# A change to a kernel

A Trainium2 kernel in Tile. Each change is traced through the code before it is run; then its result is given, and at the end why.

## The inputs

From the reference program:

~~~python
D_MODEL = 1024
BATCH = 1
SEQ = 256
DEPTH = 2
HEAD_DIM = 64
ROPE_THETA = 10000.0
Q_BLOCK = 128
LN_EPS = 1e-5
A_HEADS = 4
A_KV_RANK = 128
A_IDX_HEADS = 4
A_IDX_DIM = 64
A_TOPK_MAX = 256
B_HEADS = 4
B_BLOCK = 256
B_TOPK_BLOCKS = 3
C_HEADS = 8
C_KV_HEADS = 2
C_WINDOW = 128
N_BRANCH = 3
A_W = A_HEADS * HEAD_DIM
B_W = B_HEADS * HEAD_DIM
C_W = C_HEADS * HEAD_DIM
MIX_W = A_W + B_W + C_W
IN_SIZES = (A_W, A_KV_RANK, A_IDX_HEADS * A_IDX_DIM, A_IDX_DIM, A_IDX_HEADS,
            B_W, B_W, B_W,
            C_W, C_KV_HEADS * HEAD_DIM, C_KV_HEADS * HEAD_DIM,
            N_BRANCH * D_MODEL)
N_IN = sum(IN_SIZES)
N_EXPERTS = 16
N_GROUPS = 4
EXPERTS_PER_GROUP = N_EXPERTS // N_GROUPS
TOP_K = 2
D_EXPERT = 512
DN_ALPHA = (2 * DEPTH) ** 0.25
DN_BETA = (8 * DEPTH) ** -0.25
CHUNK = 64
N_BRANCHES = 3
BRANCH_WIDTH = 512
SB_HEADS = 8
SB_HEAD_DIM = BRANCH_WIDTH // SB_HEADS
CONV_CHANNELS = BRANCH_WIDTH
CONV_WIDTH = 31
GLA_HEADS = 4
GLA_GATE_RANK = 16
def setup_inputs(seed=0):
    out = dict(first_inputs(seed))
    for name, value in second_inputs(seed + 1).items():
        if name != "x":
            out[name + "_2"] = value
    return out
def setup_inputs(seed=0):
    import zlib
    import numpy as np
    out = dict(_drawn_inputs(seed))
    spreads = {}
    factors = {'c_sinks': 4.986, 'conv_ln_b_2': 4.765, 'gla_b_alpha_2': 8.0}
    for name, (base, spread) in spreads.items():
        noise = np.random.default_rng([zlib.crc32(name.encode()), seed]).standard_normal(out[name].shape)
        drawn = base * np.exp(spread * noise) if base else spread * noise
        out[name] = __import__('jax').numpy.asarray(drawn.astype(out[name].dtype))
    for name, factor in factors.items():
        out[name] = (out[name] * factor).astype(out[name].dtype)
    return out
~~~

## The kernel

This version passes the check below. Parts that the changes do not touch are left out, as marked.

~~~python
import concourse.bass as bass
import concourse.tile as tile
from concourse import mybir
F32 = mybir.dt.float32
F32R = mybir.dt.float32r
I32 = mybir.dt.int32
AF = mybir.ActivationFunctionType
OP = mybir.AluOpType
AX = mybir.AxisListType
PSUM = bass.MemoryType.PSUM
P = 128
S = 256
D = 1024
DFF = 2816
UNIT = 2048
RING = 4
RAW = 3
# ... lines 18 to 23 stand in the diff
        self.tc, self.nc, self.a, self.ctx = tc, tc.nc, aps, ctx
        pool = lambda name, **k: ctx.enter_context(tc.tile_pool(name=name, **k))
        self.const = pool("const", bufs=1)
        self.ring = pool("ring", bufs=1)
        self.wk = None
        self.ps = pool("ps", bufs=1, space=PSUM)
        self.units = []
        self.cur = {}
        self.ahead = AHEAD
        self.locks = set()
        self.ev = set()
# ... lines 35 to 40 stand in the diff
        if name in self.a:
            self.nc.sync.dma_start(self.a[name], ap)
# ... lines 43 to 45 left out
    def t(self, tag, shape, dt=F32, bufs=1, pool=None):
        return (pool or self.wk).tile(shape, dt, name=self.uid(tag), tag=tag, bufs=bufs)
    def p(self, tag, bufs, shape=(P, 512)):
        return self.ps.tile(list(shape), F32, name=self.uid(tag), tag=tag, bufs=bufs)
    def add_unit(self, key, nk, nc_, parts):
        self.units.append((key, nk, nc_, parts))
    def add_matrix(self, key, w, rows, c0, c1, nk):
        k = 0
        while k < rows // P:
            n = min(nk, rows // P - k)
            ap = w[k * P:(k + n) * P, c0:c1].rearrange("(k p) c -> p k c", p=P)
            self.add_unit(key, n, c1 - c0, [(0, c1 - c0, ap)])
# ... lines 58 to 73 stand in the diff
        w = nk * ncol
        with self.tc.high_priority(offset=-DEFER):
            self.nc.scalar.copy(h[:, :w], r[:, :w])
# ... lines 77 to 83 stand in the diff
        n = self.nsplit
        if n >= len(self.units):
            return False
        lo = min(self.cur.values())
        hi = max(self.cur.values())
        if n - RING < lo and (force or n < hi + self.ahead):
# ... lines 90 to 93 left out
    def take(self, t, key):
        i = self.cur[t]
        assert self.units[i][0] == key, (self.units[i][0], key)
        while t == 0 and 1 in self.cur and i - self.cur[1] > LAG:
            yield (0, 0.3)
        while i >= self.nsplit:
            if not self.pump(True):
                yield (0, 0.3)
        return self.hl[i]
    def done(self, t):
        self.cur[t] += 1
# ... lines 105 to 126 left out
        mm(out, xh, wh, start=start, stop=False)
        mm(out, xh, wl, start=False, stop=False)
        mm(out, xl, wh, start=False, stop=stop)
    def split_ps(self, h, l, ps, scale=None):
# ... lines 131 to 136 left out
    def transpose_split(self, x, h, l, n, scale=None):
# ... lines 138 to 149 left out
        self.nc.gpsimd.tensor_tensor(r, v, self.mhalf, op=OP.pow)
        return r
    def gain(self, ap, tag="gain"):
        g = self.t(tag, [P, D], bufs=2)
        self.nc.gpsimd.dma_start(g, bass.AP(tensor=ap.tensor, offset=ap.offset, ap=[[0, P], [1, D]]))
        return g
    def lock(self, name):
        while name in self.locks:
# ... lines 158 to 161 left out
    def hp(self):
        return self.tc.high_priority(offset=HP)
# ... lines 164 to 172 left out
    def rms_pre(self, t, x, g):
        nc = self.nc
        with self.hp():
            h = self.t(f"m{t}", [P, D])
            xh = self.t(f"xh{t}", [P, 8, P], F32R)
# ... lines 178 to 183 left out
        nc.scalar.activation(h, x, AF.Square, accum_out=ss[:, :1])
# ... lines 185 to 190 left out
    def rms_post(self, t, x, acc, g, half):
        nc = self.nc
        with self.hp():
            ssa = self.t("st", [P, 4], bufs=16)
            o = []
            sq = self.t(f"m{t}", [P, D])
# ... lines 197 to 206 left out
    def gemm(self, t, key, xh, xl, k0, k1, acc, ncol, kbase=0):
# ... lines 208 to 225 left out
    def ffn(self, t, x, l, which):
        nc = self.nc
        j = 0 if which == 1 else 2
        xh, xl, r, _ = yield from self.rms_pre(t, x, self.gains("norm_pre_2", l, j))
        hh, hl = [], []
        pend = None
        for c, w in self.FT:
            pg = self.p(f"acc{t}", 2)
# ... lines 234 to 239 left out
            sg = self.t(f"wt{t}", [P, 512], bufs=2)
            nc.scalar.activation(sg[:, :w], pg[:, :w], AF.Silu, scale=r)
            pu = self.p(f"acc{t}", 2)
# ... lines 243 to 252 left out
        acc = [self.p(f"acc{t}", 2) for _ in range(2)]
        k = 0
        while k < 22:
            h, lo = yield from self.take(t, "d")
# ... lines 257 to 272 left out
    def slot(self, t, i, n, dt=F32):
        return self.t(f"s{t}_{i}", [P, n, P], dt)
    def gains(self, name, l, j):
        key = (name, l, j)
        if key not in self.gcache:
            self.gcache[key] = self.gain(self.a[name][l, j] if j is not None else self.a[name][l])
        return self.gcache[key]
    def wait(self, *names):
        for n in names:
            while n not in self.ev:
                yield (0, 0.3)
    def setup(self):
# ... lines 285 to 298 stand in the diff
            self.gains("norm_pre_2", l, j)
    M2A = [("a", 1536, 512), ("gg", 2048, 512), ("qk", 2560, 512), ("lr", 4096, 16), ("q", 0, 512),
           ("k", 512, 512), ("v", 1024, 512), ("gv", 3072, 512), ("gr", 3584, 512)]
    def plan_mix2(self, l):
        w = self.a["w_in_2"][l]
        for key, c, n in self.M2A:
            self.add_matrix(key, w, D, c, c + n, 8 if n == 16 else 4)
        for b in (0, 2, 1):
            for n in range(2):
                c = 4112 + b * D + n * 512
                self.add_matrix("gate", w, D, c, c + 512, 4)
                self.add_matrix("br", self.a["w_branch_2"][l, b], 512, n * 512, n * 512 + 512, 4)
        self.add_matrix("wo", self.a["w_out_2"][l], D, 0, D, 2)
# ... lines 312 to 328 left out
        ps = self.p("tp", 2)
# ... lines 330 to 341 left out
    def tok_to_ch(self, dst, src, n, scale=None):
        ps = self.p("tp", 2, (P, 4, P))
# ... lines 344 to 349 left out
    def mix2(self, t, x, l):
        nc = self.nc
        ev = self.ev
        xh, xl, r, rh = yield from self.rms_pre(t, x, self.gains("norm_pre_2", l, 1))
# ... lines 354 to 357 left out
        V = self.m2[t] = {"gv": fl(sl(0)), "sr": fl(sl(1)), "kT": sl(2), "v": fl(sl(3)), "qT": sl(4),
# ... lines 359 to 362 left out
        for key, c, n in self.M2A:
# ... lines 364 to 380 left out
                def f(u=u):
                    self.tok_to_ch(self.m2["uT"][:, :, 30 + t * P:30 + t * P + P], u, 4)
                    ev.add(f"u{l}{t}")
# ... lines 384 to 387 left out
                nc.vector.tensor_scalar(V["gk"], acc[:, 256:], r, None, op0=OP.mult)
# ... lines 389 to 396 left out
                def f(lr=lr):
                    ps = self.p("tp", 2)
                    nc.tensor.transpose(ps[:17, :P], lr[:, :17], self.ident)
                    lrT = self.t(f"lrT{t}", [17, P])
                    nc.vector.tensor_copy(lrT, ps[:17, :P])
                    self.m2[f"lrT{t}"] = lrT
                    ev.add(f"la{l}{t}")
# ... lines 404 to 421 left out
        for i, (name, oi) in enumerate((("sb", "o0"), ("gla", "o1"), ("conv", "o0"))):
            for n in range(2):
                pg = self.p(f"acc{t}", 2)
# ... lines 425 to 428 left out
                oh, ol = V[oi]
# ... lines 430 to 445 left out
        acc = yield from self.gemm2(t, "wo", mh, ml, 8)
        yield from self.rms_post(t, x, acc, self.gains("norm_post_2", l, 1), False)
    def gemm2(self, t, key, xh, xl, nkt):
        acc = [self.p(f"acc{t}", 2) for _ in range(2)]
        k = 0
        while k < nkt:
            h, lo = yield from self.take(t, key)
# ... lines 453 to 470 left out
    def sb(self, t, l):
        nc = self.nc
        yield from self.wait(f"qkv{l}{t}")
        V = [self.m2.get(i) for i in range(2)]
        oh, ol = V[t]["o0"]
# ... lines 476 to 478 left out
        for g in range(2):
# ... lines 480 to 499 left out
            ws = []
# ... lines 501 to 527 left out
    def gla(self, t, l):
        nc = self.nc
        yield from self.wait(f"la{l}{t}")
        V = self.m2[t]
        o = self.m2
        ps = self.p("tp", 2)
# ... lines 534 to 537 left out
        ps = self.p("tp", 2)
# ... lines 539 to 546 left out
        nc.vector.tensor_mul(V["gk"], V["gk"], kd[:, :256])
# ... lines 548 to 560 left out
                    nc.tensor.matmul(pk[c][i * 64:i * 64 + 64, p, :], V["gk"][c * 64:c * 64 + 64, h * 64:h * 64 + 64],
                                     V["gv"][c * 64:c * 64 + 64, h * P:(h + 1) * P], start=True, stop=True)
        st = []
# ... lines 564 to 569 left out
                    nc.vector.scalar_tensor_tensor(s[:, p, :], o["S"][:, p, :], lam[:, p, c:c + 1], pk[c][:, p, :],
                                                   op0=OP.mult, op1=OP.add)
# ... lines 572 to 585 left out
        sq = self.t("glw", [P, 512], bufs=2)
# ... lines 587 to 591 left out
        nc.gpsimd.tensor_tensor(r, ss, self.mhalf.to_broadcast([P, 4]), op=OP.pow)
# ... lines 593 to 597 left out
        oh, ol = V["o1"]
# ... lines 599 to 602 left out
    def conv(self, l):
# ... lines 604 to 606 left out
        y = self.t("cv", [P, 4, S])
        for c in range(4):
            for j in range(31):
                u = o["uT"][:, c, j:j + S]
                w = o["cw"][:, c, j:j + 1]
                if j == 0:
                    nc.vector.tensor_scalar(y[:, c, :], u, w, o["cb"][:, 0, c:c + 1], op0=OP.mult, op1=OP.add)
                else:
                    nc.vector.scalar_tensor_tensor(y[:, c, :], u, w, y[:, c, :], op0=OP.mult, op1=OP.add)
                if j % 2:
                    yield (0, 0.6)
        yield (0, 1.0)
# ... lines 619 to 626 stand in the diff
            nc.scalar.activation(sq, y, AF.Square)
        yield (0, 1.2)
        with self.hp():
# ... lines 630 to 638 stand in the diff
            r = self.p("tp", 2)
            for t in range(2):
                nc.tensor.matmul(r[:, t * P:(t + 1) * P], v[:, 2 + t:3 + t].to_broadcast([P, P]), self.ident,
                                 start=True, stop=True)
            nc.vector.tensor_mul(y, y, r[:, None, :S].to_broadcast([P, 4, S]))
        yield (0, 1.0)
        with self.hp():
            for c in range(4):
                nc.scalar.activation(y[:, c, :], y[:, c, :], AF.Silu, bias=o["cb"][:, 2, c:c + 1], scale=o["cb"][:, 1, c:c + 1])
        yield (0, 1.5)
        for t in range(2):
            yield from self.wait(f"o0free{l}{t}")
            oh, ol = self.m2[t]["o0"]
            with self.hp():
                self.split_ps(oh, ol, y[:, :, t * P:(t + 1) * P])
            self.ev.add(f"conv{l}{t}")
# ... lines 655 to 662 stand in the diff
    def plan2(self, l):
        self.plan_ffn(l, 1)
# ... lines 665 to 680 left out
def consts():
    import numpy as np
    i = np.arange(P)
    low = (i[:, None] < i[None, :]).astype(np.float32)
    same = (i[:, None] // 64 == i[None, :] // 64)
    f = lambda x: np.ascontiguousarray(x, dtype=np.float32)
    return {
        "c_ident": np.eye(P, dtype=np.float32),
        "c_lowT": low,
        "c_negT": f(np.where(low > 0, 0.0, -1e30)),
        "c_ntri": f(-(i[:, None] >= i[None, :]).astype(np.float32)),
# ... lines 692 to 698 stand in the diff
    M1 = [("A", 0, 384), ("I", 384, 324), ("B", 708, 512), ("C", 1220, 512), ("E", 1732, 512)]
    def plan_mix1(self, l):
        w = self.a["w_in"][l]
        for key, c, n in self.M1:
            self.add_matrix(key, w, D, c, c + n, 4)
        for i in range(6):
            c = 2244 + i * 512
            self.add_matrix("gate", w, D, c, c + 512, 4)
        wb = self.a["w_branch"][l]
        self.add_matrix("brA", wb[0:256], 256, 0, D, 2)
        self.add_matrix("brB", wb[256:512], 256, 0, D, 2)
        self.add_matrix("brC", wb[512:1024], 512, 0, D, 2)
        self.add_matrix("wo", self.a["w_o"][l], D, 0, D, 2)
    def consts1(self):
        for n, shape in (("cc", [P, 2, 64]), ("ss", [P, 2, 64]), ("causal", [P, S]), ("window", [P, S])):
# ... lines 714 to 717 left out
        self.nc.gpsimd.dma_start(dst, bass.AP(tensor=ap.tensor, offset=ap.offset, ap=[[0, P], [1, n]]))
# ... lines 719 to 726 left out
        for n, shape in (("kaT", [P, S]), ("ikT", [P, S]), ("bkT", [P, 2, S]), ("ckT", [P, 2, S]),
                         ("va", [P, 2, 64]), ("bv", [P, 2, 256]), ("cv", [P, 2, 128])):
# ... lines 729 to 744 left out
        ps = self.p("tp", 2, (P, 4, P))
        k = 0
        for dst, src, n in parts:
# ... lines 748 to 751 left out
        for dst, src, n in parts:
            self.nc.scalar.copy(dst, ps[:, k:k + n, :] if len(dst.shape) == 3 else ps[:, k, :])
            k += n
    def mix1(self, t, l):
# ... lines 756 to 763 left out
        ot = o[t]
        xh = self.t(f"xh{t}", [P, 8, P], F32R)
# ... lines 766 to 771 left out
        for key, c, n in self.M1:
# ... lines 773 to 783 left out
                def f(w=w):
                    self.tr([(ot["aqT"], w, 2)])
                    ev.add(f"A{l}{t}")
# ... lines 787 to 792 left out
                def f(w=w):
                    self.tr([(ot["iqT"], w, 2), (o["ikT"][:, ks], w[:, 256:384], 1)])
                    ev.add(f"I{l}{t}")
# ... lines 796 to 798 left out
                def f(w=w):
                    self.tr([(ot["bqT"], w[:, :256], 2), (o["bkT"][:, :, ks], w[:, 256:], 2)])
# ... lines 801 to 813 left out
                def f(w=w, w2=w2):
                    self.tr([(ot["cqT"][:, 2:4, :], w, 2), (o["ckT"][:, 0, ks], w[:, 256:384], 1),
                             (o["ckT"][:, 1, ks], w2, 1)])
                    ev.add(f"C{l}{t}")
# ... lines 818 to 828 left out
        for i, (b, c0, n) in enumerate((("A", 0, 2), ("B", 2, 2), ("C", 4, 4))):
            yield from self.wait(f"o{b}{l}{t}")
            acc = yield from self.gemm2(t, "br" + b, ot["oh"][:, c0:c0 + n, :], ot["ol"][:, c0:c0 + n, :], n)
            for j in range(2):
                ms = m[:, j * 512:j * 512 + 512]
                g = ot["gates"][:, 2 * i + j, :]
                if i == 0:
                    nc.vector.scalar_tensor_tensor(ms, g, 1.0, acc[j], op0=OP.add, op1=OP.mult)
                else:
                    nc.vector.scalar_tensor_tensor(g, g, 1.0, acc[j], op0=OP.add, op1=OP.mult)
                    nc.vector.tensor_add(ms, ms, g)
        yield (0, 1.5)
        mh = self.t(f"xh{t}", [P, 8, P], F32R)
# ... lines 842 to 844 left out
        if t == 0:
            yield from self.wait(f"oC{l}1")
            o["gb"] = [self.gain(self.a["ln1_" + n][l], "pr") for n in "gb"]
# ... lines 848 to 873 stand in the diff
            for j in range(2):
                h = 2 * j + i
                self.nc.tensor.matmul(banks[i][:, j, :nk], q(h), k(h), start=True, stop=True)
        return banks
    def attend(self, t, banks, mask, sink, v, oh, ol):
        nc = self.nc
        nk = P * (t + 1)
        p = self.t("pr", [P, 4, S], bufs=2)
        mx = self.t("st", [P, 4], bufs=16)
        for h in range(4):
            nc.vector.tensor_tensor_reduce(out=p[:, h, :nk], in0=banks[h % 2][:, h // 2, :nk], in1=mask, scale=0.125,
                                           scalar=-1e30 if sink is None else sink[:, h:h + 1],
                                           op0=OP.add, op1=OP.max, accum_out=mx[:, h:h + 1])
        nm = self.t("st", [P, 4], bufs=16)
        nc.vector.tensor_scalar_mul(nm, mx, -1.0)
        sm = self.t("st", [P, 4], bufs=16)
# ... lines 890 to 922 left out
    def att1(self, t, l):
# ... lines 924 to 928 left out
        ot = o[t]
        nk = P * (t + 1)
        ks = slice(t * P, t * P + P)
        half = lambda h: slice((h % 2) * 64, (h % 2) * 64 + 64)
        ps = self.p("tp", 2)
# ... lines 934 to 937 left out
        ps = self.p("tp", 2)
# ... lines 939 to 961 left out
        for i in range(8):
            m8 = self.t(f"m8{t}", [P, 8], bufs=2)
# ... lines 964 to 985 left out
        for g in range(2):
            yield from self.lock("att")
            banks = self.scores(4, lambda h: ot["cqT"][half(h), 2 * g + h // 2, :],
                                lambda h: o["ckT"][half(h), (h + g) % 2, :nk], nk)
            yield (1.0 * (t + 1), 0.3)
            yield from self.attend(t, banks, self.window[:, S - nk:], o["sink"][:, 4 * g:4 * g + 4],
                                   lambda h, kt: o["cv"][:, kt, g * 64:g * 64 + 64],
                                   ot["oh"][:, 4 + 2 * g:6 + 2 * g, :], ot["ol"][:, 4 + 2 * g:6 + 2 * g, :])
            self.unlock("att")
        self.ev.add(f"oC{l}{t}")
        yield (0, 0)
    def load_consts(self, *names):
        for n, shape in names:
            c = self.t("k" + n, shape)
# ... lines 1000 to 1006 stand in the diff
        nc = self.nc
        self.one = self.t("one", [P, 1], pool=self.const)
        nc.vector.memset(self.one, 1.0)
        self.rb = self.t("rb", [P, 16], pool=self.const)
        self.bcast(self.rb, self.a["router_b"], 16)
        self.rk = [self.t(f"rk{t}", [P, 16], pool=self.const) for t in range(2)]
        self.comb = [self.t(f"comb{t}", [P, 16], pool=self.const) for t in range(2)]
        self.msk = [self.t(f"msk{t}", [P, 16], pool=self.const) for t in range(2)]
        self.ovf = [self.t(f"ovf{t}", [P, 1], pool=self.const) for t in range(2)]
        self.flag = self.t("flag", [1, 1], I32, pool=self.const)
    def plan_moe(self, l):
        g, u, d = (self.a["moe_w_" + n][l] for n in ("gate", "up", "down"))
        dn = lambda e, h: self.add_matrix("dn", d[e], 512, h * 512, h * 512 + 512, 4)
        for e in range(17):
            if e < 16:
                self.add_matrix("mg", g[e], D, 0, 512, 4)
            if e:
                dn(e - 1, 0)
            if e < 16:
                self.add_matrix("mu", u[e], D, 0, 512, 4)
            if e:
                dn(e - 1, 1)
    def route(self, t, l):
# ... lines 1030 to 1121 stand in the diff
            ps = self.p("tp", 2, (P, 2, 4, 64))
# ... lines 1123 to 1250 stand in the diff
                for j in range(4):
                    c = (4 * k + j) * P
                    nc.tensor.transpose(ps[:, j, :], x[:, c:c + P], self.ident)
                v.tensor_copy(xT[:, 4 * k:4 * k + 4, t * P:(t + 1) * P], ps)
        ws = []
        for t in range(2):
            w = self.t(f"rov{t}", [P, 2, 16])
            v.tensor_scalar(w[:, 0, :], self.rk[t], 64.0 - 1000.0, None, op0=OP.is_ge)
            v.tensor_tensor(w[:, 1, :], w[:, 0, :], self.comb[t], op=OP.mult)
            ws.append(w)
        for e in range(16):
            wt = []
            for n in ("gate", "up"):
# ... lines 1264 to 1270 stand in the diff
                    for k in range(8):
                        nc.tensor.matmul(ps, xT[:, k, t * P:(t + 1) * P], w[:, k, :], start=k == 0, stop=k == 7)
                h = self.t("y", [P, 512], bufs=2)
                nc.scalar.activation(h, pg, AF.Silu)
                v.tensor_mul(h, h, pu)
                ps = self.p("tp", 2, (P, 4, P))
                for j in range(4):
                    nc.tensor.transpose(ps[:, j, :], h[:, j * P:(j + 1) * P], self.ident)
                v.tensor_copy(hT[:, t], ps)
            w = self.t("XE", [P, 4, D], bufs=2)
            nc.sync.dma_start(w, self.a["moe_w_down"][l, e].rearrange("(k p) f -> p k f", p=P))
            for t in range(2):
                for j in range(2):
                    s = slice(j * 512, j * 512 + 512)
                    ps = self.p("tp", 2)
                    for k in range(4):
# ... lines 1287 to 1295 stand in the diff
        self.setup()
        self.consts_moe()
# ... lines 1298 to 1300 left out
        for l in range(2):
            with self.tc.tile_pool(name=f"mix{l}", bufs=1, reuse_waits="tile") as self.wk:
                self.consts1()
# ... lines 1304 to 1311 stand in the diff
            self.consts2()
            self.drive(self.threads2(out=out))
# ... lines 1314 to 1325 stand in the diff
    i = np.arange(P)
    j = np.arange(S)
    inv = 1.0 / (10000.0 ** (np.arange(0, 64, 2, dtype=np.float32) / np.float32(64)))
    ang = (np.arange(S, dtype=np.float32)[:, None] * inv[None, :].astype(np.float32)).astype(np.float32)
    cos, sin = np.cos(ang), np.sin(ang)
    f = lambda x: np.ascontiguousarray(x, dtype=np.float32)
    two = lambda a, b: f(np.concatenate([a, b], 1).reshape(2, P, 64).transpose(1, 0, 2))
    q = i[:, None] + P
    ok = j[None, :] <= q
    return {
        "c_cc": two(cos, cos),
        "c_ss": two(-sin, sin),
        "c_causal": f(np.where(ok, 0.0, -1e30)),
# ... lines 1339 to 1364 left out
~~~

## The check

Each version is built for the chip and then run in the instruction-level simulator with its race detector on. The run must end, and the outputs must be finite and agree with the reference within bounds. A version can fail by a data race, a semaphore race, a deadlock, NaN or inf, wrong values, a read of memory that it has not written, or a refusal by the build. The simulator fills memory that was never written with NaN and refuses most reads of bytes that still belong to an earlier tile. Tile gives a tile its slot at its first write; tiles of one tag take their slots in the order in which the code first writes them, while other ready work may be reordered; a deadlock over slots is found when the kernel is built.

## Change 1, to the kernel above

~~~diff
--- before.py
+++ after.py
@@ -18,6 +18,7 @@
 AHEAD = 2
 LAG = 1
 HP = 100
+EXTRA = 4
 DEFER = 0
 class Net:
     def __init__(self, tc, ctx, aps):
@@ -35,6 +36,8 @@
         self.nraw = 0
         self.nsplit = 0
         self.raw = {}
+        self.phase = (0, 0)
+        self.out = [0, 0]
         self.hl = {}
         self.n = 0
     def dbg(self, name, ap):
@@ -58,16 +61,15 @@
             k += n
     def _dma(self, n):
         key, nk, ncol, parts = self.units[n]
-        r = self.t("raw", [P, UNIT], F32, bufs=RAW, pool=self.ring)
+        r = self.t("raw2", [P, UNIT], F32, bufs=EXTRA) if self.extra(n) else self.t("raw", [P, UNIT], F32, bufs=RAW, pool=self.ring)
+        self.out[self.extra(n)] += 1
         v = r[:, :nk * ncol].rearrange("p (k c) -> p k c", k=nk)
         for a, b, ap in parts:
             self.nc.sync.dma_start(v[:, :, a:b], ap)
         self.raw[n] = r
     def _split(self, n):
         key, nk, ncol, parts = self.units[n]
-        while self.nraw <= n:
-            self._dma(self.nraw)
-            self.nraw += 1
+        self.prefetch()
         r = self.raw.pop(n)
         h = self.t("wh", [P, UNIT], F32R, bufs=RING, pool=self.ring)
         l = self.t("wl", [P, UNIT], F32R, bufs=RING, pool=self.ring)
@@ -77,7 +79,16 @@
             self.nc.vector.tensor_sub(l[:, :w], r[:, :w], h[:, :w])
         f = lambda x: x[:, :w].rearrange("p (k c) -> p k c", k=nk)
         self.hl[n] = (f(h), f(l))
-        while self.nraw < min(len(self.units), n + 1 + RAW):
+        self.out[self.extra(n)] -= 1
+        self.prefetch()
+    def extra(self, n):
+        a, b = self.phase
+        return a <= n < b and (n - a) % (RAW + EXTRA) >= RAW
+    def prefetch(self):
+        while self.nraw < len(self.units):
+            x = self.extra(self.nraw)
+            if self.out[x] >= (EXTRA if x else RAW):
+                break
             self._dma(self.nraw)
             self.nraw += 1
     def pump(self, force=False):
@@ -285,14 +296,18 @@
         nc = self.nc
         self.gcache = {}
         self.ident = self.t("ident", [P, P], pool=self.const)
+        self.lowT = self.t("lowT", [P, P], pool=self.const)
+        self.ones = self.t("ones", [P, P], pool=self.const)
         nc.scalar.dma_start(self.ident, self.a["c_ident"])
         self.mhalf = self.t("mhalf", [P, 1], pool=self.const)
         nc.vector.memset(self.mhalf, -0.5)
         self.x = []
         for t in range(2):
             x = self.t(f"x{t}", [P, D], pool=self.const)
-            nc.scalar.dma_start(x, self.a["x"][0, t * P:(t + 1) * P, :])
+            nc.sync.dma_start(x, self.a["x"][0, t * P:(t + 1) * P, :])
             self.x.append(x)
+        nc.gpsimd.dma_start(self.lowT, self.a["c_lowT"])
+        nc.gpsimd.dma_start(self.ones, self.a["c_ones"])
     def next_gain(self, l, j):
         l, j = (l, j + 1) if j < 2 else (l + 1, 0)
         if l < 2:
@@ -619,8 +634,8 @@
         with self.hp():
             ps = self.p("tp", 2)
             for c in range(4):
-                nc.tensor.matmul(ps[:, :S], self.cmean, y[:, c, :], start=c == 0, stop=c == 3)
-            nc.vector.tensor_sub(y, y, ps[:, None, :S].to_broadcast([P, 4, S]))
+                nc.tensor.matmul(ps[:, :S], self.ones, y[:, c, :], start=c == 0, stop=c == 3)
+            nc.vector.scalar_tensor_tensor(y, ps[:, None, :S].to_broadcast([P, 4, S]), -1.0 / 512, y, op0=OP.mult, op1=OP.add)
         yield (1.8, 1.2)
         sq = o["uT"][:, :, 30:]
         with self.hp():
@@ -630,9 +645,9 @@
             ps = self.p("tp", 2)
             for t in range(2):
                 for c in range(4):
-                    nc.tensor.matmul(ps[:, t:t + 1], sq[:, c, t * P:(t + 1) * P], self.cmean[:, :1], start=c == 0, stop=c == 3)
+                    nc.tensor.matmul(ps[:, t:t + 1], sq[:, c, t * P:(t + 1) * P], self.ones[:, :1], start=c == 0, stop=c == 3)
             v = self.t("st", [P, 4], bufs=16)
-            nc.vector.tensor_scalar(v[:, :2], ps[:, :2], 1e-6, None, op0=OP.add)
+            nc.vector.tensor_scalar(v[:, :2], ps[:, :2], 1.0 / 512, 1e-6, op0=OP.mult, op1=OP.add)
             nc.gpsimd.tensor_tensor(v[:, 2:], v[:, :2], self.mhalf.to_broadcast([P, 2]), op=OP.pow)
         yield (0.9, 1.5)
         with self.hp():
@@ -655,8 +670,8 @@
             self.dbg(f"d_conv{l}{t}", oh.bitcast(F32))
         yield (0, 0)
     def consts2(self):
-        for n, shape in (("lowT", [P, P]), ("negT", [P, P]), ("ntri", [P, P]), ("nones", [P, P]),
-                         ("ctri", [P, P]), ("cind", [P, 2]), ("cmean", [P, P])):
+        for n, shape in (("negT", [P, P]), ("ntri", [P, P]), ("nones", [P, P]),
+                         ("ctri", [P, P]), ("cind", [P, 2])):
             c = self.t("c" + n, shape)
             self.nc.gpsimd.dma_start(c, self.a["c_" + n])
             setattr(self, n, c)
@@ -692,7 +707,6 @@
         "c_nones": f(-np.ones((P, P))),
         "c_ctri": f(((i[:, None] > i[None, :]) & same) / 16.0),
         "c_cind": f((i[:, None] // 64 == np.arange(2)[None, :]) / 16.0),
-        "c_cmean": f(np.full((P, P), 1.0 / 512)),
     }
 ALPHA = 4.0 ** 0.25
 class Net1(Net):
@@ -848,26 +862,30 @@
         acc = yield from self.gemm2(t, "wo", mh, ml, 8)
         yield from self.ln(t, acc, *o["gb"])
     def ln(self, t, acc, g, b):
-        nc = self.nc
-        x = self.x[t]
         bs = self.t("bns", [P, 2, 6], bufs=2)
         for j in range(2):
-            s = slice(j * 512, j * 512 + 512)
-            nc.vector.scalar_tensor_tensor(x[:, s], x[:, s], ALPHA, acc[j], op0=OP.mult, op1=OP.add)
-            nc.vector.bn_stats(bs[:, j, :], x[:, s])
+            self.ln_in(t, j, acc[j], bs)
         yield from self.ln_tail(t, bs, g, b)
+    def ln_in(self, t, j, acc, bs):
+        x = self.x[t][:, j * 512:j * 512 + 512]
+        with self.hp():
+            self.nc.vector.scalar_tensor_tensor(x, x, ALPHA, acc, op0=OP.mult, op1=OP.add)
+            self.nc.vector.bn_stats(bs[:, j, :], x)
     def ln_tail(self, t, bs, g, b):
         nc = self.nc
         x = self.x[t]
-        mv = self.t("st", [P, 4], bufs=16)
-        nc.vector.bn_aggr(mv[:, :2], bs)
-        nc.vector.tensor_scalar(mv[:, 2:3], mv[:, 1:2], 1e-5, None, op0=OP.add)
-        nc.gpsimd.tensor_tensor(mv[:, 3:4], mv[:, 2:3], self.mhalf, op=OP.pow)
-        yield (0, 3.0)
-        nc.vector.tensor_scalar(x, x, mv[:, 0:1], mv[:, 3:4], op0=OP.subtract, op1=OP.mult)
-        nc.vector.tensor_mul(x, x, g)
-        nc.vector.tensor_add(x, x, b)
-        yield (0, 3.0)
+        with self.hp():
+            mv = self.t("st", [P, 4], bufs=16)
+            nc.vector.bn_aggr(mv[:, :2], bs)
+            nc.vector.tensor_scalar(mv[:, 2:3], mv[:, 1:2], 1e-5, None, op0=OP.add)
+            nc.gpsimd.tensor_tensor(mv[:, 3:4], mv[:, 2:3], self.mhalf, op=OP.pow)
+            for j in range(2):
+                s = slice(j * 512, j * 512 + 512)
+                nc.vector.scalar_tensor_tensor(x[:, s], x[:, s], mv[:, 0:1], g[:, s], op0=OP.subtract, op1=OP.mult)
+            for j in range(2):
+                s = slice(j * 512, j * 512 + 512)
+                nc.vector.scalar_tensor_tensor(x[:, s], x[:, s], mv[:, 3:4], b[:, s], op0=OP.mult, op1=OP.add)
+        yield (0, 4.0)
     def scores(self, nh, q, k, nk):
         banks = [self.p("att", 2, (P, 2, 256)) for _ in range(2)]
         for i in range(2):
@@ -1000,7 +1018,10 @@
             self.nc.gpsimd.dma_start(c, self.a["c_" + n])
             setattr(self, "k" + n, c)
     def consts_route(self):
-        self.load_consts(("lowT", [P, P]), ("ones", [P, P]), ("keys", [P, 20]))
+        self.load_consts(("keys", [P, 4]))
+        self.two = [self.t(f"two{t}", [P, 8]) for t in range(2)]
+        for t in range(2):
+            self.nc.vector.memset(self.two[t], 3e38)
         self.rw = self.t("rw", [P, 8, 16])
         self.nc.gpsimd.dma_start(self.rw, self.a["router_w"].rearrange("(k p) e -> p k e", p=P))
     def consts_moe(self):
@@ -1030,92 +1051,88 @@
         nc = self.nc
         v = nc.vector
         x = self.x[t]
-        xT = self.t(f"xh{t}", [P, 8, P])
-        for k in range(2):
-            ps = self.p("tp", 2, (P, 4, P))
-            for j in range(4):
-                c = (4 * k + j) * P
-                nc.tensor.transpose(ps[:, j, :], x[:, c:c + P], self.ident)
-            if k:
-                v.tensor_copy(xT[:, 4:8, :], ps)
-            else:
-                nc.scalar.copy(xT[:, 0:4, :], ps)
-        yield (0.9, 0.8)
-        ps = self.p("tp", 2)
-        for k in range(8):
-            nc.tensor.matmul(ps[:, :16], xT[:, k, :], self.rw[:, k, :], start=k == 0, stop=k == 7)
-        yield (0.9, 0.3)
-        tl = lambda n, w: self.t(f"r{n}{t}", [P, w])
-        aff, sel, s1, oh, ky = (tl(n, 16) for n in ("aff", "sel", "s1", "oh", "ky"))
-        pr = tl("pr", 24)
-        sm = tl("sm", 16)
-        nc.scalar.activation(aff, ps[:, :16], AF.Tanh, scale=0.5)
-        v.tensor_scalar(aff, aff, 1.0, 0.5, op0=OP.add, op1=OP.mult)
-        v.tensor_add(sel, aff, self.rb)
-        s4 = sel.rearrange("p (g e) -> p g e", e=4)
-        p6 = pr.rearrange("p (g e) -> p g e", e=6)
-        v.tensor_add(p6[:, :, 0:3], s4[:, :, 0:3], s4[:, :, 1:4])
-        v.tensor_add(p6[:, :, 3:5], s4[:, :, 0:2], s4[:, :, 2:4])
-        v.tensor_add(p6[:, :, 5:6], s4[:, :, 0:1], s4[:, :, 3:4])
-        gs, gm, km = sm[:, 0:4], sm[:, 4:5], sm[:, 5:6]
-        gk = sm[:, 8:12]
-        v.tensor_reduce(gs, p6, axis=AX.X, op=OP.max)
-        v.tensor_reduce(gm, gs, axis=AX.X, op=OP.max)
-        v.scalar_tensor_tensor(gk, gs, gm, self.kkeys[:, 16:20], op0=OP.is_equal, op1=OP.mult)
-        v.tensor_reduce(km, gk, axis=AX.X, op=OP.max)
-        v.tensor_scalar(gk, gk, km, None, op0=OP.is_equal)
-        v.tensor_scalar(gk, gk, -1.0, 1e30, op0=OP.add, op1=OP.mult)
-        v.tensor_add(s1.rearrange("p (g e) -> p g e", e=4), s4, gk[:, :, None].to_broadcast([P, 4, 4]))
-        yield (0, 2.5)
-        msk = self.msk[t]
-        for i in range(2):
-            mx, km = sm[:, 12 + 2 * i:13 + 2 * i], sm[:, 13 + 2 * i:14 + 2 * i]
-            v.tensor_reduce(mx, s1, axis=AX.X, op=OP.max)
-            v.scalar_tensor_tensor(ky, s1, mx, self.kkeys[:, 0:16], op0=OP.is_equal, op1=OP.mult)
-            v.tensor_reduce(km, ky, axis=AX.X, op=OP.max)
-            if i == 0:
-                v.tensor_scalar(oh, ky, km, None, op0=OP.is_equal)
-                v.scalar_tensor_tensor(s1, oh, -1e31, s1, op0=OP.mult, op1=OP.add)
-            else:
-                v.scalar_tensor_tensor(msk, ky, km, oh, op0=OP.is_equal, op1=OP.add)
-        ws = sm[:, 4:5]
-        comb = self.comb[t]
-        v.tensor_tensor_reduce(out=comb, in0=aff, in1=msk, scale=1.0, scalar=0.0, op0=OP.mult, op1=OP.add, accum_out=ws)
-        v.reciprocal(sm[:, 5:6], ws)
-        v.tensor_scalar(comb, comb, sm[:, 5:6], None, op0=OP.mult)
-        yield (0, 1.5)
+        tl = lambda n, *w: self.t(f"r{n}{t}", [P, *w])
+        with self.hp():
+            xT = self.t(f"xh{t}", [P, 8, P])
+            for k in range(2):
+                ps = self.p("tp", 2, (P, 4, P))
+                for j in range(4):
+                    c = (4 * k + j) * P
+                    nc.tensor.transpose(ps[:, j, :], x[:, c:c + P], self.ident)
+                if k:
+                    v.tensor_copy(xT[:, 4:8, :], ps)
+                else:
+                    nc.scalar.copy(xT[:, 0:4, :], ps)
+            ps = self.p("att", 2)
+            for k in range(8):
+                nc.tensor.matmul(ps[:, :16], xT[:, k, :], self.rw[:, k, :], start=k == 0, stop=k == 7)
+            aff, s1, ky = tl("aff", 16), tl("s1", 16), tl("ky", 16)
+            sel, pr, sm = tl("sel", 4, 8), tl("pr", 4, 6), tl("sm", 16)
+            nc.scalar.activation(aff, ps[:, :16], AF.Tanh, scale=0.5)
+            v.tensor_scalar(aff, aff, 1.0, 0.5, op0=OP.add, op1=OP.mult)
+            g4 = lambda y: y.rearrange("p (g e) -> p g e", e=4)
+            v.tensor_add(sel.rearrange("p g (a e) -> p g a e", a=2), g4(aff)[:, :, None, :].to_broadcast([P, 4, 2, 4]),
+                         g4(self.rb)[:, :, None, :].to_broadcast([P, 4, 2, 4]))
+            v.tensor_add(pr[:, :, 0:4], sel[:, :, 0:4], sel[:, :, 1:5])
+            v.tensor_add(pr[:, :, 4:6], sel[:, :, 0:2], sel[:, :, 2:4])
+            gs, gm, km, gk = sm[:, 0:4], sm[:, 4:5], sm[:, 5:6], sm[:, 8:12]
+            v.tensor_reduce(gs, pr, axis=AX.X, op=OP.max)
+            v.tensor_reduce(gm, gs, axis=AX.X, op=OP.max)
+            v.scalar_tensor_tensor(gk, gs, gm, self.kkeys, op0=OP.is_equal, op1=OP.mult)
+            v.tensor_reduce(km, gk, axis=AX.X, op=OP.max)
+            v.tensor_scalar(gk, gk, km, -1e30, op0=OP.is_lt, op1=OP.mult)
+            v.tensor_add(g4(s1), sel[:, :, 0:4], gk[:, :, None].to_broadcast([P, 4, 4]))
+            m8, two = tl("m8", 8), self.two[t]
+            v.max(out=m8, in_=s1)
+            v.tensor_copy(two[:, 0:2], m8[:, 0:2])
+            v.match_replace(out=s1, in_to_replace=two, in_values=s1, imm_value=-3e38)
+            msk = self.msk[t]
+            v.tensor_scalar(msk, s1, -2e38, None, op0=OP.is_le)
+        yield (3.0, 3.0)
         if t == 1:
             yield from self.wait(f"route{l}0")
-        ps = self.p("tp", 2)
-        nc.tensor.matmul(ps[:, :16], self.klowT, msk, start=True, stop=t == 0)
-        if t == 1:
-            nc.tensor.matmul(ps[:, :16], self.kones, self.msk[0], start=False, stop=True)
-        v.scalar_tensor_tensor(self.rk[t], msk, -1000.0, ps[:, :16], op0=OP.mult, op1=OP.add)
+        with self.hp():
+            ps = self.p("att", 2)
+            if t == 1:
+                nc.tensor.matmul(ps[:, :16], self.ones, self.msk[0], start=True, stop=False)
+            nc.tensor.matmul(ps[:, :16], self.lowT, msk, start=t == 0, stop=True)
+            v.scalar_tensor_tensor(self.rk[t], msk, -1000.0, ps[:, :16], op0=OP.mult, op1=OP.add)
         v.tensor_tensor(ky, ps[:, :16], msk, op=OP.mult)
         v.tensor_reduce(sm[:, 6:7], ky, axis=AX.X, op=OP.max)
         v.tensor_scalar(self.ovf[t], sm[:, 6:7], 64.0, None, op0=OP.is_ge)
+        comb = self.comb[t]
+        v.tensor_tensor_reduce(out=comb, in0=aff, in1=msk, scale=1.0, scalar=0.0, op0=OP.mult, op1=OP.add,
+                               accum_out=sm[:, 12:13])
+        v.reciprocal(sm[:, 13:14], sm[:, 12:13])
+        v.tensor_scalar(comb, comb, sm[:, 13:14], None, op0=OP.mult)
         self.ev.add(f"route{l}{t}")
         yield (0.3, 0.5)
     def moe(self, l):
         nc = self.nc
         v = nc.vector
-        xs, oh, ohw = [], [], []
+        ks2 = self.t("s2", [P, 64])
+        v.tensor_add(ks2, self.ident[:, 0:64], self.ident[:, 64:128])
+        iota = self.t("iota", [P, 64])
+        ps = self.p("att", 2)
+        nc.tensor.matmul(ps[:, :64], self.ones, self.lowT[:, :64], start=True, stop=True)
+        v.tensor_scalar(iota, ps[:, :64], -1000.0, None, op0=OP.add)
+        xs = []
         for t in range(2):
             a = self.t(f"xsh{t}", [P, D], F32R)
             b = self.t(f"xsl{t}", [P, D], F32R)
             nc.scalar.copy(a, self.x[t])
             v.tensor_sub(b, self.x[t], a)
             xs.append((a, b))
-            o = self.t(f"oh{t}", [P, 16, 64], F32R)
-            rk = self.rk[t]
-            v.tensor_tensor(o, self.kiota[:, None, :].to_broadcast([P, 16, 64]), rk[:, :, None].to_broadcast([P, 16, 64]),
-                            op=OP.is_equal)
-            oh.append(o)
-        ps = self.p("tp", 2)
-        nc.tensor.matmul(ps[:1, :1], self.ovf[0], self.one, start=True, stop=False)
-        nc.tensor.matmul(ps[:1, :1], self.ovf[1], self.one, start=False, stop=True)
-        v.tensor_copy(self.flag, ps[:1, :1])
-        XE = {}
+        OH, OW, XE, OT = {}, {}, {}, {}
+        bc = lambda y, g: y[:, 4 * g:4 * g + 4, None].to_broadcast([P, 4, 64])
+        def onehot(g):
+            for t in range(2):
+                OH[g, t] = self.t(f"oh{t}", [P, 4, 64], F32R, bufs=2)
+                with self.hp():
+                    v.tensor_tensor(OH[g, t], iota[:, None, :].to_broadcast([P, 4, 64]), bc(self.rk[t], g), op=OP.is_equal)
+            for t in range(2):
+                OW[g, t] = self.t(f"ow{t}", [P, 4, 64], bufs=2)
+                v.tensor_tensor(OW[g, t], OH[g, t].bitcast(F32), bc(self.comb[t], g), op=OP.mult)
         def gather(g, c):
             if c == 0:
                 XE[g] = self.t("XE", [P, 4, 8, 2, 64], F32R, bufs=2)
@@ -1123,128 +1140,143 @@
             for hl in range(2):
                 for t in range(2):
                     nc.tensor.matmul(ps[:, hl].rearrange("p e s -> p (e s)"), xs[t][hl][:, c * P:(c + 1) * P],
-                                     oh[t][:, 4 * g:4 * g + 4, :].rearrange("p e s -> p (e s)"), start=t == 0, stop=t == 1)
+                                     OH[g, t].rearrange("p e s -> p (e s)"), start=t == 0, stop=t == 1)
             dst = XE[g][:, :, c, :, :].rearrange("p e h s -> p h e s")
-            for hl in range(2):
-                if hl:
-                    v.tensor_copy(dst[:, hl], ps[:, hl])
-                else:
-                    nc.scalar.copy(dst[:, hl], ps[:, hl])
-        ot = [self.t(f"ohT{t}", [P, 16, P]) for t in range(2)]
-        def onehot_T(e0):
+            with self.hp():
+                nc.scalar.copy(dst[:, 0], ps[:, 0])
+                v.tensor_copy(dst[:, 1], ps[:, 1])
+        def onehot_T(e):
+            ps = self.p("tp", 2, (P, 2, P))
             for t in range(2):
-                if e0 == 0:
-                    w = self.t("gain", [P, 16, 64], bufs=2)
-                    v.tensor_tensor(w, oh[t].bitcast(F32), self.comb[t][:, :, None].to_broadcast([P, 16, 64]), op=OP.mult)
-                    ohw.append(w)
-                ps = self.p("tp", 2, (P, 4, P))
-                for i in range(4):
-                    for b in (0, 64):
-                        nc.tensor.matmul(ps[b:b + 64, i, :], ohw[t][:, e0 + i, :], self.ident, start=True, stop=True)
-                nc.scalar.copy(ot[t][:, e0:e0 + 4, :], ps)
+                for b in (0, 64):
+                    nc.tensor.matmul(ps[b:b + 64, t, :], OW[e // 4, t][:, e % 4, :], self.ident, start=True, stop=True)
+            OT[e] = self.t("ohT", [P, 2, P], bufs=3)
+            with self.hp():
+                nc.scalar.copy(OT[e], ps)
         acc = [[self.p(f"acc{t}", 2) for _ in range(2)] for t in range(2)]
-        def take(key):
-            h, lo = yield from self.take(0, key)
-            return h, lo
         def done():
             self.done(0)
             self.done(1)
-        def gemm1(e, key, act):
-            ps = self.p("att", 2)
-            xe = XE[e // 4][:, e % 4]
-            for half in range(2):
-                h, lo = yield from take(key)
-                for j in range(4):
-                    k = 4 * half + j
-                    st = xe[:, k].rearrange("p h s -> p (h s)")
-                    nc.tensor.matmul(ps, st, h[:, j, :], start=k == 0, stop=False)
-                    nc.tensor.matmul(ps, st, lo[:, j, :], start=False, stop=k == 7)
-                done()
-                yield (1.75, 0)
-                if half == 0 and key == "mu" and e:
-                    scatter(e - 1, 0)
-                    yield (1.7, 0)
-            p = self.t("pe" + key, [P, 512], bufs=1)
-            if act:
-                nc.scalar.copy(p, ps)
-            else:
-                v.tensor_copy(p, ps)
-            return p
-        HX = {}
-        Y = {}
-        def combine(e, pg, pu):
-            ps = self.p("tp", 2, (P, 8, 64))
-            for i, p in enumerate((pg, pu)):
-                for c in range(4):
-                    nc.tensor.matmul(ps[:, 4 * i + c, :], p[:, c * P:(c + 1) * P], self.ks2, start=True, stop=True)
-            sg = self.t("sg", [P, 4, 64], bufs=1)
-            nc.scalar.activation(sg, ps[:, 0:4, :], AF.Silu)
-            v.tensor_mul(sg, sg, ps[:, 4:8, :])
+        PG = {}
+        def gemm1(e, key, half):
+            h, lo = yield from self.take(0, key)
+            if half == 0:
+                PG[key] = self.p("att", 2)
+            ps = PG[key]
+            for j in range(4):
+                k = 4 * half + j
+                st = XE[e // 4][:, e % 4, k].rearrange("p h s -> p (h s)")
+                nc.tensor.matmul(ps, st, h[:, j, :], start=k == 0, stop=False)
+                nc.tensor.matmul(ps, st, lo[:, j, :], start=False, stop=k == 7)
+            done()
+            if half:
+                p = self.t("pe" + key, [P, 512])
+                with self.hp():
+                    if key == "mg":
+                        nc.scalar.copy(p, ps)
+                    else:
+                        v.tensor_copy(p, ps)
+                PG[key] = p
+            yield (1.75, 0)
+        HX, Y, SG = {}, {}, {}
+        def fold(p):
+            ps = self.p("tp", 2, (P, 4, 64))
+            for c in range(4):
+                nc.tensor.matmul(ps[:, c, :], p[:, c * P:(c + 1) * P], ks2, start=True, stop=True)
+            return ps
+        def combine_g(e):
+            ps = fold(PG["mg"])
+            SG[e] = self.t("sg", [P, 4, 64])
+            with self.hp():
+                nc.scalar.activation(SG[e], ps, AF.Silu)
+        def combine_u(e):
+            ps = fold(PG["mu"])
+            sg = SG.pop(e)
             hx = self.t("hx", [P, 4, 2, 64], F32R, bufs=2)
-            nc.scalar.copy(hx[:, :, 0, :], sg)
-            v.tensor_sub(hx[:, :, 1, :], sg, hx[:, :, 0, :])
+            with self.hp():
+                v.tensor_mul(sg, sg, ps)
+                nc.scalar.copy(hx[:, :, 0, :], sg)
+                v.tensor_sub(hx[:, :, 1, :], sg, hx[:, :, 0, :])
             HX[e] = hx
         def gemm2(e, half):
-            h, lo = yield from take("dn")
+            h, lo = yield from self.take(0, "dn")
             ps = self.p("tp", 2)
             for k in range(4):
                 st = HX[e][:, k].rearrange("p h s -> p (h s)")
                 nc.tensor.matmul(ps, st, h[:, k, :], start=k == 0, stop=False)
                 nc.tensor.matmul(ps, st, lo[:, k, :], start=False, stop=k == 3)
             done()
-            y = self.t("y", [P, 512], bufs=2)
-            nc.scalar.copy(y, ps)
-            Y[e, half] = y
+            Y[e, half] = self.t("y", [P, 512], bufs=2)
+            with self.hp():
+                nc.scalar.copy(Y[e, half], ps)
             yield (1.75, 0)
         def scatter(e, half):
             for t in range(2):
-                nc.tensor.matmul(acc[t][half], ot[t][:, e, :], Y[e, half], start=e == 0, stop=e == 15)
+                nc.tensor.matmul(acc[t][half], OT[e][:, t, :], Y[e, half], start=e == 0, stop=e == 15)
+            return 1.7, 0
+        onehot(0)
+        ps = self.p("att", 2)
+        nc.tensor.matmul(ps[:1, :1], self.ovf[0], self.one, start=True, stop=False)
+        nc.tensor.matmul(ps[:1, :1], self.ovf[1], self.one, start=False, stop=True)
+        v.tensor_copy(self.flag, ps[:1, :1])
         for c in range(8):
             gather(0, c)
             yield (0.45, 0.1)
         for e in range(17):
+            g, c = e // 4 + 1, 2 * (e % 4)
             if e < 16:
-                pg = yield from gemm1(e, "mg", True)
+                yield from gemm1(e, "mg", 0)
+            if e >= 2:
+                yield scatter(e - 2, 1)
+            if e < 16:
+                yield from gemm1(e, "mg", 1)
+                onehot_T(e)
+            if e < 12:
+                if c == 0:
+                    onehot(g)
+                gather(g, c)
+                yield (1.0, 0)
             if e:
                 yield from gemm2(e - 1, 0)
             if e < 16:
-                if e % 4 == 0:
-                    onehot_T(e)
-                pu = yield from gemm1(e, "mu", False)
+                combine_g(e)
                 if e < 12:
-                    for c in range(2 * (e % 4), 2 * (e % 4) + 2):
-                        gather(e // 4 + 1, c)
-                    yield (0.9, 0)
+                    gather(g, c + 1)
+                yield (1.0, 0)
+                yield from gemm1(e, "mu", 0)
+            if e:
+                yield scatter(e - 1, 0)
+            if e < 16:
+                yield from gemm1(e, "mu", 1)
             else:
-                scatter(e - 1, 0)
-            if e == 14:
-                gb = [self.gain(self.a["ln2_" + n][l]) for n in "gb"]
+                gb = self.t("raw2", [P, 2, D], bufs=EXTRA)
+                for i, n in enumerate("gb"):
+                    ap = self.a["ln2_" + n][l]
+                    nc.gpsimd.dma_start(gb[:, i, :], bass.AP(tensor=ap.tensor, offset=ap.offset, ap=[[0, P], [1, D]]))
             if e:
                 yield from gemm2(e - 1, 1)
             if e < 16:
-                combine(e, pg, pu)
-                yield (1.7, 0)
-            if e:
-                scatter(e - 1, 1)
-                yield (1.7, 0)
-        for t in range(2):
-            for j in range(2):
-                s = slice(j * 512, j * 512 + 512)
-                v.scalar_tensor_tensor(self.x[t][:, s], self.x[t][:, s], ALPHA, acc[t][j], op0=OP.mult, op1=OP.add)
+                combine_u(e)
+                yield (0.5, 0)
+        scatter(15, 1)
+        bs = [self.t(f"bn{t}", [P, 2, 6]) for t in range(2)]
+        for j in range(2):
+            for t in range(2):
+                self.ln_in(t, j, acc[t][j], bs[t])
         reg = nc.values_load(self.flag[0:1, 0:1], min_val=0, max_val=256)
         with self.tc.If(reg > 0):
             self.overflow(l, xs)
+            for t in range(2):
+                for j in range(2):
+                    v.bn_stats(bs[t][:, j, :], self.x[t][:, j * 512:j * 512 + 512])
         for t in range(2):
-            bs = self.t("bns", [P, 2, 6], bufs=2)
-            for j in range(2):
-                v.bn_stats(bs[:, j, :], self.x[t][:, j * 512:j * 512 + 512])
-            yield from self.ln_tail(t, bs, *gb)
+            yield from self.ln_tail(t, bs[t], gb[:, 0, :], gb[:, 1, :])
     def overflow(self, l, xs):
         nc = self.nc
         v = nc.vector
-        xT = self.t("ohT0", [P, 8, S])
+        xT = self.t("raw2", [P, 8, S], bufs=EXTRA)
         for t in range(2):
-            x = self.t("XE", [P, D], bufs=2)
+            x = self.t("raw2", [P, D], bufs=EXTRA)
             v.tensor_add(x, xs[t][0].bitcast(F32), xs[t][1].bitcast(F32))
             for k in range(2):
                 ps = self.p("tp", 2, (P, 4, P))
@@ -1264,7 +1296,7 @@
                 w = self.t("XE", [P, 8, 512], bufs=2)
                 nc.sync.dma_start(w, self.a["moe_w_" + n][l, e].rearrange("(k p) f -> p k f", p=P))
                 wt.append(w)
-            hT = self.t("ohT1", [P, 2, 4, P])
+            hT = self.t("raw2", [P, 2, 4, P], bufs=EXTRA)
             for t in range(2):
                 pg, pu = self.p("att", 2), self.p("att", 2)
                 for ps, w in ((pg, wt[0]), (pu, wt[1])):
@@ -1287,9 +1319,11 @@
                         nc.tensor.matmul(ps, hT[:, t, k, :], w[:, k, s], start=k == 0, stop=k == 3)
                     v.scalar_tensor_tensor(self.x[t][:, s], ps, ws[t][:, 1, e:e + 1], self.x[t][:, s], op0=OP.mult, op1=OP.add)
     def build(self, out):
+        last = []
         for l in range(2):
             self.plan_mix1(l)
             self.plan_moe(l)
+            last.append(len(self.units))
         for l in range(2):
             self.plan2(l)
         self.cur = {0: 0, 1: 0}
@@ -1304,8 +1338,9 @@
                 self.consts_route()
                 self.drive([self.att1(0, l), self.att1(1, l), first(0, l), first(1, l)])
             with self.tc.tile_pool(name=f"moe{l}", bufs=1, reuse_waits="tile") as self.wk:
-                self.load_consts(("s2", [P, 64]), ("iota", [P, 64]))
                 self.ahead = RING - 1
+                self.phase = (self.nraw, last[l])
+                self.prefetch()
                 self.drive([self.moe(l)])
                 self.ahead = AHEAD
         with self.tc.tile_pool(name="second", bufs=1, reuse_waits="tile") as self.wk:
@@ -1314,12 +1349,9 @@
 def consts_moe():
     import numpy as np
     f = lambda x: np.ascontiguousarray(x, dtype=np.float32)
-    i = np.arange(P)
     return {
         "c_ones": f(np.ones((P, P))),
-        "c_s2": f(i[:, None] % 64 == np.arange(64)[None, :]),
-        "c_iota": f(np.broadcast_to(np.arange(64) - 1000.0, (P, 64))),
-        "c_keys": f(np.broadcast_to(np.concatenate([16.0 - np.arange(16), 4.0 - np.arange(4)]), (P, 20))),
+        "c_keys": f(np.broadcast_to(4.0 - np.arange(4), (P, 4))),
     }
 def consts1():
     import numpy as np
~~~

### Trace

1. Hunks in order.
- `EXTRA = 4`, `phase`, `out`: new counters.
- `_dma`, `_split`, `extra`, `prefetch`: some units land in tag `raw2` (4 × [P,2048]) of `self.wk`.
- `setup`: `lowT` and `ones` move to `const`; `x` loads on sync.
- `conv`, `consts2`, `consts`: `cmean` becomes `ones` plus a 1/512 factor.
- `ln`, `ln_in`, `ln_tail`: regrouped under `hp`.
- `consts_route`: `keys` [P,4], `two{t}` [P,8] set to 3e38.
- `route`: doubled `sel`, `max` and `match_replace`, PSUM tag `att`.
- `moe`: `ks2` and `iota` built on chip; tags `oh`, `ow` (2), `ohT` (3); loop reordered; `gb` in `raw2`; `bn{t}`.
- `overflow`: `xT`, `x`, `hT` in `raw2`.
- `build`, `consts_moe`: phase bounds; `c_s2`, `c_iota` dropped.

2. Can `self.raw.pop(n)` miss? If `nraw == n`, every earlier unit is split, both counters are 0, and the leading `self.prefetch()` issues unit n. With a = `nraw` at phase start and `out[0]` = 3, the first `prefetch` stops. The next three splits issue a, a+1, a+2, then a+3..a+6 go to `raw2` and a+7 waits on `raw`. A fifth `raw2` tile is traced only after `self.out[...] -= 1`, which follows the copy and subtract that read the older tile, so no slot cycle forms.

3. Does `extra(n)` differ between DMA and split? The new phase starts at `self.nraw`, so units already in flight give False. They were False when issued too, being at or above the old b. All units of the phase are taken inside `moe(l)`, so `raw2` is only allocated while `self.wk` is the moe pool.

4. Unit order against `plan_moe` (mg, mg, dn(e-1,0), mu, mu, dn(e-1,1)). The loop takes mg0, mg1, `gemm2(e-1,0)`, mu0, mu1, `gemm2(e-1,1)`. At e=0 the dn units are skipped; at e=16 only two dn are taken. The assert in `take` holds on every trip.

5. Slots in the loop.
- `y` (2): Y[e-1,1] is written at the end of trip e and scattered early in trip e+1, before Y[e,0] is written. At most two are live.
- `ohT` (3): OT[e] is written after `scatter(e - 2, 1)`; e-1 and e are live.
- `XE` (2): XE[2] is first written at e=4; XE[0] was last read by mu1 at e=3. Trips 0..3 gather c = 0..7 for g=1; trips 8..11 fill g=3.
- `oh`, `ow` (2): `onehot(2)` runs at e=4; OW[0] was last read by `onehot_T(3)`.
- `sg`, `pemg`, `pemu` (1): each is written and read within one trip.
- `hx` (2): HX[e-1] is last read just before `combine_u(e)`.
Scatter half 0 covers experts 0..15 on trips 1..16. Half 1 covers 0..14 on trips 2..16, and `scatter(15, 1)` follows the loop. Start is at expert 0 and stop at 15, each in its own `acc` bank.

6. PSUM. Tags stay `tp`, `att`, `acc0`, `acc1`, two banks each, 8 in all. The open mg group holds one `att` bank while scatters write `acc` banks, so no second start flag clears its bits. In `onehot_T` four matmuls share a bank with `start=True, stop=True`; the Trainium skill page "PSUM — Partial Sum Buffer" states that this flag clears bits, not data, and nothing accumulates here. All of [P,2,P] is written before the copy. Could `route` hold an `att` bank that `scores` needs? Thread 0 passes `wait(f"oC{l}1")` and its own `oC` first, so all scores are traced earlier. For t=1 the `ones` matmul carries the start and the `lowT` matmul adds to it.

7. On-chip constants. `ks2[p,s]` is 1 for p=s or p=s+64, equal to `i % 64 == s`. `ones.T @ lowT[:, :64]` counts i<j, giving j; minus 1000 reproduces `c_iota`. `lowT` and `ones` are written in `setup`, before any reader. No printed line still names `klowT`, `kones`, `kiota` or `cmean`; the left-out lines cannot be checked.

8. Routing values. `sel[g]` is e0..e3 twice. Slices 0:4 + 1:5 give pairs 01, 12, 23, 30; slices 0:2 + 2:4 give 02, 13. All six pairs appear. `gk` holds key 4..1 on maximal groups; `is_lt km` times -1e30 leaves 0 on the chosen group only. `two[:, 0:2]` takes the two leading entries of `m8`, and the other six stay 3e38 from the memset, a value `s1` never holds. Replaced entries become -3e38, masked ones sit near -1e30, so `is_le -2e38` marks the two winners. The Trainium skill does not say how `match_replace` treats a value that finds no match, nor the order of the eight maxima; this reading takes no replacement and descending order. `sm` columns 12 and 13 are written before they are read. The `sel` add has three free dims, all operands in SBUF.

9. Norms. `(x - mean) * g`, then `* rstd + b`, equals the old chain. In `conv`, `ps * (-1/512) + y` has one PSUM input and two free dims, and the variance becomes sum/512 + 1e-6. `bs[t]` is written by `ln_in` outside the `If` and rewritten inside it, so `bn_aggr` reads written bytes on either path.

10. `raw2` at the tail. When `gb` is written at e=16, at most the last dn unit is unsplit, so three slots are released by earlier instructions. Inside the `If`, `gb` stays live until `ln_tail`, `xT` through the expert loop, and the two `x` tiles make four. Each `x` ends with its transposes, leaving two slots for the sixteen `hT`. Slots come from a free pool, so no `hT` waits on `gb`. Sizes are 8192, 8192, 4096, 4096 bytes, within the slot.

11. SBUF in the moe phase, bytes per partition. Ring: (3+4+4) × 8192 = 90112. Const as printed: 1536 + 32 + 8192 + 32 + 64 + 384 + 64 + 32 = 10336. Moe pool: s2 and iota 512, xs 16384, oh and ow 8192, XE 32768, ohT 3072, pe 4096, sg 1024, hx 4096, y 4096, raw2 32768, bn 128, st 512, rov 256 = 107904. Total 208352. The Trainium skill page "SBUF — State Buffer" gives about 208 KiB usable, which leaves about 4,500. The mix and second pools each give up two [P,P] tiles against the 1024 bytes gained by `const`.

12. Weighing. No printed line gives a certain fault. Possible ones, in the order met: a build refusal for space if left-out const tiles exceed about 4,500 bytes, a slot deadlock on `raw2` inside the `If`, then wrong routing from the unmatched 3e38 entries. The riskiest new access is the DMA into a reused `raw2` slot. The version is expected to pass.

Verdict before the run: it passes the check (chance of passing: 70 in 100).

### Result

The version deadlocked.

~~~text
DeadlockException: Deadlock detected!
Tile wh_1302_5818 (needed by I-5820, InstTensorCopy from kernel.py::78) is waiting for a slot of tag 'wh' of pool 'ring' (bufs=4); all of that tag's slots are held by wh_1295_5779, wh_964_4172, wh_971_4200, wh_977_4222.
Tile raw2_983_4256 (needed by I-4254, BassTileConditionalBlock from kernel.py::1267) is waiting for a slot of tag 'raw2' of pool 'moe0' (bufs=4); only 1 of that tag's slots is held (by raw2_974_4208), but this control-flow block can't start until as many are free as its body uses.
Tile raw_1304_5822 (needed by I-5823, InstDMACopy from kernel.py::68) is waiting for a slot of tag 'raw' of pool 'ring' (bufs=3); all of that tag's slots are held by raw_1297_5783, raw_973_4204, raw_979_4226.
If the tiles on a line above must be live at the same time, raise bufs= for their tag or give some of them another tag.
  line 1392, in kernel: with tile.TileContext(nc) as tc, ExitStack() as ctx:
~~~

## Trying a fix

The `raw2` line is the root: the conditional block I-4254 needs slots of tag `raw2` in pool `moe0`, and one of the four is held by `raw2_974_4208`. That is likely `gb`, by its place: written on trip 16, read only by `ln_tail` after the block. The body of `overflow` writes `xT`, two `x` and sixteen `hT` in `raw2`: nineteen tiles, so it uses all four slots. The block reserves them before it starts, even when its condition is false; reuse inside it, which step 10 counted on, cannot help. The `wh` and `raw` lines follow from the stalled block. A repair must leave no `raw2` tile live across the block. A separate tag for `gb` would cost 8192 bytes against the about 4,500 counted in step 11, so `gb` moves behind the block.

~~~diff
--- before.py
+++ after.py
@@ -1249,9 +1249,4 @@
             if e < 16:
                 yield from gemm1(e, "mu", 1)
-            else:
-                gb = self.t("raw2", [P, 2, D], bufs=EXTRA)
-                for i, n in enumerate("gb"):
-                    ap = self.a["ln2_" + n][l]
-                    nc.gpsimd.dma_start(gb[:, i, :], bass.AP(tensor=ap.tensor, offset=ap.offset, ap=[[0, P], [1, D]]))
             if e:
                 yield from gemm2(e - 1, 1)
@@ -1270,4 +1265,8 @@
                 for j in range(2):
                     v.bn_stats(bs[t][:, j, :], self.x[t][:, j * 512:j * 512 + 512])
+        gb = self.t("raw2", [P, 2, D], bufs=EXTRA)
+        for i, n in enumerate("gb"):
+            ap = self.a["ln2_" + n][l]
+            nc.gpsimd.dma_start(gb[:, i, :], bass.AP(tensor=ap.tensor, offset=ap.offset, ap=[[0, P], [1, D]]))
         for t in range(2):
             yield from self.ln_tail(t, bs[t], gb[:, 0, :], gb[:, 1, :])
~~~

Every `raw2` weight tile is read before the block and `gb` is now first written after it, so all four slots can become free for the body. `gb` then takes a released slot and `ln_tail` reads it. The tags and the space total stay as they were, and no other tag allocated in the body has a tile held across it. What remains is a fault that the deadlock hid, such as the unmatched 3e38 entries in routing. Chance of passing: 82 in 100.

The patched version passed the check.

The run confirms that with `gb` behind the block the deadlock is gone and nothing else fails the check; the patched version was not run on a chip. The patch cures the fault for the check and gives up loading `gb` before the block. "A repair must leave no `raw2` tile live across the block" is too strong: a body that draws at most three also fits, so giving `hT` another tag, which leaves the body `xT` and two `x`, is another possible repair.

## Why change 1 failed

The rule comes from the message: a `tc.If` block cannot start until as many slots of a tag are free as its body uses. Freeing the last slot, with the body's 19 `raw2` tiles left as they were, was enough, which fits a demand of four. Before the change `gb` sat in tag `gain`, which `overflow` never used, so the block did not wait for it.

On a chip. The build stops while the instructions are being ordered, so no program exists and nothing reaches a chip.

The trace in hindsight. Step 10 reached the place and closed it wrongly: "Each `x` ends with its transposes, leaving two slots for the sixteen `hT`. Slots come from a free pool, so no `hT` waits on `gb`." It counted tiles live at one moment, as in straight-line code, and assumed without checking that the `If` body takes slots one tile at a time. The printed code showed `gb` written before `with self.tc.If(reg > 0):` and read after it, in the tag that the body draws from. No tag drawn in the old `overflow` had a tile read after the block.

Step 12 listed a slot deadlock on `raw2` inside the `If` as possible, yet called the reused `raw2` DMA the riskiest access. Its sentence "No printed line gives a certain fault" is false: the place of `gb` and the tiles that the body draws are both printed. The sums of step 11 recount correctly (208352, about 4,500 left). Its other two suspects are unchanged in the patched version: `match_replace` against 3e38 passed in the simulator only, and space was not refused.

To carry over. When a change lets a `tc.If` body share a tag with tiles from outside it, count the tiles the body uses from that tag, at most `bufs` of them, and compare the count with `bufs` minus the tiles of the tag that are written before the block, not used in it, and read after it. The cap at `bufs` is inferred from the patched version, whose body draws 19 `raw2` tiles with `bufs=4`. Peak liveness inside the body is not the test.
